# Residual block: gated recurrence, Fourier mixing and a convolutional gated feed-forward network

A Trainium2 kernel in Tile, and a series of changes to it. Each change is traced through the code, then its result is given.

`K.run` works through a recurrence, a Fourier mix, an output projection and a feed-forward part, with most matmul operands split into a high and a low `F32R` tile and multiplied as three products. `ffn` walks 22 blocks, each formed from seven Strassen-type products in four PSUM half-tiles, followed by a nine-tap convolution mainly on ScalarE and VectorE, `gelu`, and a GpSimd product in `glu` that goes to `G` in DRAM. `down` then runs seven phases over 11 pairs of blocks, keeping partial sums in the PSUM tiles `X` and `Y` and popping deferred `tasks` two per step from step 1 on. Large SBUF tiles take tags that `Slots` hands out and takes back, and small temporaries share the tags `ghi`, `graw`, `glo` and `rb` of the pool `gate`, which has `bufs=1`. Semaphores follow from the accesses to each tile, and a tile takes its slot after the last access to the tile that held it.

## The inputs

The reference program's inputs, by name, type and shape:

~~~text
x: float32 [1, 1024, 1024]
c: float32 [1, 1024]
ctx: float32 [1, 256, 1024]
c_ctx: float32 [1024]
mod_w: float32 [1, 1024, 6144]
mod_b: float32 [1, 6144]
norm1_g: float32 [1, 1024]
norm2_g: float32 [1, 1024]
w_in: float32 [1, 1024, 4608]
lru_conv_w: float32 [1, 4, 1024]
lru_conv_b: float32 [1, 1024]
lru_ga_w: float32 [1, 2, 8, 128, 128]
lru_ga_b: float32 [1, 2, 1024]
lru_gx_w: float32 [1, 2, 8, 128, 128]
lru_gx_b: float32 [1, 2, 1024]
lru_lambda: float32 [1, 2, 1024]
w_fourier: float32 [1, 512, 1024]
w_lru_out: float32 [1, 1024, 1024]
w_o: float32 [1, 1024, 1024]
ffn_w_up: float32 [1, 1024, 5632]
ffn_conv_w: float32 [1, 3, 3, 5632]
ffn_conv_b: float32 [1, 5632]
ffn_w_down: float32 [1, 2816, 1024]
final_g: float32 [1024]
~~~

## The kernel

This version passes the check below. Parts that the changes do not touch are left out, as marked.

~~~python
import math
from collections import deque
import numpy as np
import concourse.bass as bass
from concourse import mybir
F32 = mybir.dt.float32
F32R = mybir.dt.float32r
AF = mybir.ActivationFunctionType
OP = mybir.AluOpType
S, D, C = 1024, 1024, 256
KT = D // 128
GH, GW = 16, 64
FF = 2816
NP = FF // 128
EPS = 1e-6
N4, N5, N4B = 33, 12, 15
def rev(ap):
    step, n = ap.ap[-1]
    return bass.AP(tensor=ap.tensor, offset=ap.offset + step * (n - 1), ap=[ap.ap[0], [-step, n]])
class Slots:
    def __init__(self, tc, pool):
        self.tc, self.pool = tc, pool
        self.wide = tc.alloc_tile_pool(name="wide", bufs=1)
# ... lines 24 to 29 left out
    def narrow(self):
        assert len(self.f5) == N5
        self.wide.release()
        self.wide = self.tc.alloc_tile_pool(name="narrow", bufs=1, reuse_waits="tile")
        self.f5 = deque(f"c{i}" for i in range(N4B))
        self.since.update((x, self.n) for x in self.f5)
    def room(self):
        return len(self.f4)
    def room_all(self):
        return len(self.f4) + len(self.f5)
    def other(self, n):
        if not self.f4 or not self.f5:
            return not self.f4
        if self.f5[0][0] == "b":
            return len(self.f5) >= len(self.f4)
        return n <= 1024 and (len(self.f4) <= self.keep or self.since[self.f5[0]] < self.since[self.f4[0]])
    def get(self, shape, dt=F32, big=False, any_=False):
        if big or any_ and self.other(math.prod(shape[1:])):
            tag = self.f5.popleft()
        else:
            tag = self.f4.popleft()
        self.n += 1
        t = (self.pool if tag[0] == "a" else self.wide).tile(list(shape), dt, name=f"s{self.n}", tag=tag)
        self.tag[id(t)] = (tag, t)
        return t
    def free(self, *ts):
        for t in ts:
            tag, _ = self.tag.pop(id(t))
            (self.f4 if tag[0] == "a" else self.f5).append(tag)
            self.n += 1
            self.since[tag] = self.n
class Weight:
    def __init__(self, k, load, shape, scale=None, hi="act", lo="dve"):
        self.k, self._load, self.shape, self.scale = k, load, shape, scale
        self.hi_eng, self.lo_eng = hi, lo
        self.raw = self.hi = self.lo = None
    def load(self):
        self.raw = self.k.sl.get(self.shape, any_=self.k.any_)
        self._load(self.raw)
    def prep(self):
        if self.scale is not None:
            self.k.nc.gpsimd.tensor_tensor(self.raw, self.raw, self.scale(), op=OP.mult)
# ... lines 72 to 79 left out
    def done(self):
        self.k.sl.free(self.hi, self.lo)
        self.hi = self.lo = None
class K:
    def __init__(self, tc, pools, a):
        self.tc, self.nc = tc, tc.nc
        self.cp, self.sp, self.gp, self.dp = pools
        self.pp = tc.alloc_tile_pool(name="psum", bufs=1, space=bass.MemoryType.PSUM)
# ... lines 88 to 95 left out
    def copy(self, eng, out, in_):
        if eng == "act":
            self.nc.scalar.activation(out, in_, AF.Copy)
        elif eng == "dve":
            self.nc.vector.tensor_copy(out, in_)
        else:
            self.nc.gpsimd.tensor_scalar(out, in_, 1.0, None, op0=OP.mult)
    def sub(self, eng, out, a, b):
        (self.nc.vector if eng == "dve" else self.nc.gpsimd).tensor_tensor(out, a, b, op=OP.subtract)
    def big(self):
        return self.pp.tile([128, 1024], F32, name="big", tag="big", bufs=3)
    def sm(self):
        return self.pp.tile([128, 512], F32, name="sm", tag="sm", bufs=2)
# ... lines 109 to 125 left out
    def do_split(self):
        while self.np <= self.ns:
            self.q[self.np].prep()
            self.np += 1
        self.q[self.ns].split()
        self.ns += 1
# ... lines 132 to 152 left out
    def setup(self):
        nc, a = self.nc, self.a
        self.ident = self.cp.tile([128, 128], F32, name="ident")
# ... lines 156 to 158 left out
        self.sel = self.cp.tile([128, 32], F32, name="sel")
# ... lines 160 to 162 left out
        self.tiny = self.cp.tile([128, 1], F32, name="tiny")
        nc.vector.memset(self.tiny, 1e-30)
        self.eps = self.cp.tile([128, 1], F32, name="eps")
        nc.vector.memset(self.eps, EPS)
        self.dummy = self.cp.tile([128, 1], F32, name="dummy")
        def rows(ap):
            return ap.rearrange("(r p) -> r p", p=128)
# ... lines 170 to 184 left out
        for bi, b in enumerate(blocks):
# ... lines 186 to 190 left out
            if bi < 2:
                col = self.cp.tile([128, n], F32, name=f"par{bi}")
            elif bi == 2:
                self.rest = self.cp.tile([128, 512], F32, name="rest")
# ... lines 195 to 207 left out
    def par_load(self, i, eng, part=None):
        o = 0
        for n, (name, ap, r) in enumerate(self.bsrc[i]):
            if part in (None, n):
                eng.dma_start(self.blocks[i][0][o:o + r, :], ap)
            o += r
    def par_block(self, i):
        t, n, col = self.blocks[i]
        ps = self.sm()
        self.nc.tensor.transpose(ps[:, :n], t[:n, :], self.ident[:n, :n])
        self.nc.vector.tensor_copy(col, ps[:, :n])
        self.sl.free(t)
    def par_rest(self):
# ... lines 221 to 226 left out
        self.copy("act", self.rest[:, 0:o], ps[:, 0:o])
    def fcw(self, tap, tile):
        r = tap * 44 + tile
        return self.par["fcw"][r // 99][:, r % 99:r % 99 + 1]
    def silu(self):
        nc = self.nc
        self.s = self.cp.tile([128, KT, 32], F32, name="s")
# ... lines 234 to 237 left out
    def warm(self, f):
        self.nc.scalar.activation(self.dummy, self.tiny, f)
    def softplus(self):
# ... lines 241 to 243 left out
        t = [self.cp.tile([128, 16], F32, name=f"sp{i}") for i in range(4)]
        self.c4 = self.cp.tile([128, 16], F32, name="c4")
        self.cm8 = self.cp.tile([128, 16], F32, name="cm8")
# ... lines 247 to 263 left out
    def mod_row(self, q):
        row = self.sl.get([128, 1024], any_=True)
        src = self.a["mod_b"][0:1, q * 1024:(q + 1) * 1024]
        self.nc.sync.dma_start(row, bass.AP(tensor=src.tensor, offset=src.offset, ap=[[0, 128], [1, 1024]]))
        return row
# ... lines 269 to 313 left out
    def mod_mm(self, ts):
# ... lines 315 to 321 left out
        row = self.gp.tile([128, 512], F32, name="rowbuf", tag="rb")
# ... lines 323 to 325 left out
    def mod_cols(self, g, row):
# ... lines 327 to 333 left out
        def stream(v):
            t = self.cp.tile([128, 2, 2], F32, name=f"mc{g}{v}")
            nc.vector.tensor_tensor(t, pv[:, v], mb, op=OP.add)
            al = self.cp.tile([128, 2], F32, name=f"al{g}{v}")
# ... lines 338 to 340 left out
        return stream
    def mod_bcast(self, q, acc, h):
        nc = self.nc
        row = self.g1row if q == 2 else self.g2row
# ... lines 345 to 349 left out
    def mod_sums(self, q, acc, h):
        nc = self.nc
        if h == 0:
            self.cols = self.cp.tile([128, 8], F32, name=f"cols{q}")
# ... lines 354 to 360 left out
        if h:
# ... lines 362 to 364 left out
            else:
                self.a2 = self.cp.tile([128, 8], F32, name="a2")
                nc.vector.scalar_tensor_tensor(self.a2, t, 1.0, self.par["n2g"], op0=OP.add, op1=OP.mult)
    def rstd(self, ss):
# ... lines 369 to 372 left out
        r = self.cp.tile([128, n], F32, name=f"r{self.nr}")
        t = self.cp.tile([128, n], F32, name=f"t{self.nr}")
        nc.scalar.activation(t, ss, AF.Sqrt, bias=self.eps, scale=1.0 / D)
        def rest():
            v.tensor_scalar(ss, ss, 1.0 / D, EPS, op0=OP.mult, op1=OP.add)
            v.reciprocal(r, t)
# ... lines 379 to 389 left out
    def start(self):
# ... lines 391 to 406 left out
        ss = self.cp.tile([128, 10], F32, name="ss1")
        def squares(ts, t0):
            for i, x in enumerate(ts):
                junk = sl.get([128, 1024], any_=True)
                nc.scalar.activation(junk, x, AF.Square, accum_out=ss[:, t0 + i:t0 + i + 1])
                sl.free(junk)
# ... lines 413 to 450 left out
        self.hh, self.hl, self.ch, self.cl = [], [], [], []
        def norm(k, al, be):
            hi, lo = sl.get([128, S], F32R), sl.get([128, S], F32R)
            f = sl.get([128, S], any_=True)
            nc.scalar.activation(hi, xT[k], AF.Identity, bias=be, scale=al)
            nc.vector.tensor_scalar(f, xT[k], al, be, op0=OP.mult, op1=OP.add)
            self.sub("dve", lo, f, hi.bitcast(F32))
            sl.free(xT[k], f)
            self.hh.append(hi)
            self.hl.append(lo)
# ... lines 461 to 547 left out
    def gate_act(self, j, ps):
        self.sr[j] = self.sl.get([128, S], any_=self.any_)
        self.nc.scalar.activation(self.sr[j], ps, AF.Sigmoid)
# ... lines 551 to 556 left out
    def w_gate(self, j):
        nc, a = self.nc, self.a
        kk = self
        class G:
            small = True
            def load(s):
                s.raw = kk.gp.tile([128, 4, 128], F32, name="graw", tag="graw")
                nc.sync.dma_start(s.raw[:, 0:2, :], a["lru_ga_w"][0, :, j].rearrange("d p f -> p d f"))
                nc.sync.dma_start(s.raw[:, 2:4, :], a["lru_gx_w"][0, :, j].rearrange("d p f -> p d f"))
            def split(s):
                s.hi = kk.gp.tile([128, 4, 128], F32R, name="ghi", tag="ghi")
                s.lo = kk.gp.tile([128, 4, 128], F32R, name="glo", tag="glo")
                kk.copy("dve", s.hi, s.raw)
                kk.sub("dve", s.lo, s.raw, s.hi.bitcast(F32))
            def prep(s):
                pass
            def done(s):
                pass
        return G()
    def w_rows(self, ap, k, scale, lo="pool"):
        nc = self.nc
        w = Weight(self, lambda t: nc.sync.dma_start(t, ap[k * 128:(k + 1) * 128, :]), [128, 1024],
                   scale=scale, hi="act", lo=lo)
        w.small = False
        return w
    def plan(self):
        a = self.a
        win = a["w_in_b"]
        q = self.q
        LX, LY, GF, GR = 0, 1024, 2048, 3072
        mix = dict(hi="dve", lo="dve")
        q.append(self.w_cols(win, GR, hi="act", lo="pool"))
        q.append(self.w_cols(win, LX, hi="dve", lo="pool"))
        for j in range(8):
            q.append(self.w_cols(win, LX + 128 * (j + 1) if j < 7 else GR + 128,
                                 **(mix if j else dict(hi="act", lo="pool"))))
            q.append(self.w_gate(j))
            q.append(self.w_cols(win, LY + 128 * j, **mix))
        wr = a["w_lru_out_b"]
        for j in range(2, 12):
            if j < 8:
                q.append(self.w_cols(win, GR + 128 * j))
            if j >= 4:
                q.append(self.w_cols(wr, 128 * (j - 4)))
        for j in range(8):
            q.append(self.w_cols(win, GF + 128 * j, lo="pool" if j else "dve"))
        for k in range(8):
            q.append(self.w_rows(a["w_o"][0], k, None, "pool" if k % 2 else "dve"))
    def proj(self, w, ps, chunks=(0, 1), ks=range(KT)):
        return self.mm3([ps[:, c * 512:(c + 1) * 512] for c in chunks],
                        lambda k: w.hi[:, k, :], lambda k: w.lo[:, k, :],
                        lambda k, c: self.hh[k][:, chunks[c] * 512:(chunks[c] + 1) * 512],
                        lambda k, c: self.hl[k][:, chunks[c] * 512:(chunks[c] + 1) * 512], ks, 0 in ks, KT - 1 in ks)
# ... lines 610 to 635 left out
    def usplit(self, u):
        uh, ulo = [self.sl.get([128, C + S], F32R, big=True) for _ in range(2)]
        self.copy("act", uh, u)
        self.sub("dve", ulo, u, uh.bitcast(F32))
        return u, uh, ulo
# ... lines 641 to 675 left out
    def decay(self, j, RI, U):
# ... lines 677 to 685 left out
        U = self.usplit(U) if U is not None else None
# ... lines 687 to 706 left out
    def lru(self):
# ... lines 708 to 711 left out
        U = self.usplit(u)
        for j in range(8):
# ... lines 714 to 719 left out
            RI = self.gates(j, U)
# ... lines 721 to 768 left out
    def fold(self, k):
        nc, sl = self.nc, self.sl
        H, Q = 512, 256
# ... lines 772 to 775 left out
        e = self.gp.tile([128, H + 2], F32, name="fe", tag="ghi")
        o = self.gp.tile([128, H], F32, name="fo", tag="glo")
# ... lines 778 to 795 left out
    def fourier(self):
        nc, sl, a = self.nc, self.sl, self.a
        self.any_ = True
        H, Q = 512, 256
        sl.keep = 6
        tc_ = self.gp.tile([128, 128], F32, name="tc_", tag="graw")
        nc.sync.dma_start(tc_, a["tab_c"])
        self.ones = self.cp.tile([128, 128], F32R, name="ones")
        nc.vector.memset(self.ones.bitcast(F32), 1.0)
        self.mid = self.cp.tile([128, KT, 2], F32R, name="mid")
        wk = [sl.get([128, 1040], F32R, any_=True) for _ in range(2)]
        def views(w):
            return [w[:, 264 * i:264 * i + 264].rearrange("p (g c) -> p g c", g=4) for i in range(2)] + \
                   [w[:, 528 + 256 * i:784 + 256 * i].rearrange("p (g c) -> p g c", g=4) for i in range(2)]
# ... lines 810 to 813 left out
        def w_load(k):
            wraw[k] = self.gp.tile([128, 4, 128], F32, name="wraw", tag="rb")
            nc.scalar.dma_start(wraw[k], a["w_in_f"][k].rearrange("p (g r) -> p g r", g=4))
# ... lines 817 to 863 left out
        def step(*ks):
            for k in ks:
                next(folds[k])
# ... lines 867 to 874 left out
        V = []
        def evacuate():
            nonlocal vn, alt
            sl.free(*wk)
            vm.extend(self.gp.tile([2, 348], F32R, name="vm", tag=t) for t in ("ghi", "glo"))
            for x in vm:
                nc.gpsimd.memset(x[:, 252:].bitcast(F32), 0.0)
            alt = self.gp.tile([2, 258], F32R, name="alt", tag="rb")
# ... lines 883 to 911 left out
        def both(x):
            return bass.AP(tensor=x.tensor, offset=x.offset, ap=[x.ap[0], [65, 2], [128, 2], [1, 63]])
# ... lines 914 to 933 left out
        COLS = (0, 258), (258, 514), (514, 770), (770, 1026)
# ... lines 935 to 941 left out
        yc, ys = [], []
        def pair(t):
            def lhs(n, s):
                return V[t][s][:, n // 4, n % 4, :]
            ps, pt = self.big(), self.sm()
            outs = ps[0:126, 0:258], ps[0:126, H:H + Q], ps[0:126, H + Q:], pt[0:126, 0:Q]
            mids = [vm[i][:, 126 * t:126 * t + 126] for i in range(2)]
            for i, o in enumerate(outs):
                position(o, i, 126, lhs, None if i else mids)
            sl.free(*V[t])
            c, s = sl.get([128, 2, H + 2], F32R, any_=True), sl.get([128, 2, H], F32R, any_=True)
            nc.gpsimd.memset(c[:, :, H + 1:].bitcast(F32), 0.0)
            nc.gpsimd.memset(s[:, :, 0:1].bitcast(F32), 0.0)
            yc.append(c)
            ys.append(s)
            sets = []
            for i, (o, y) in enumerate(zip(outs, (c, c, s, s))):
                def at(x):
                    x = x[0:126, 0:H + (i == 0)]
                    return x[:, 1::2] if i % 2 else x[:, 2::2] if i else x[:, 0::2]
                n = (257, 256, 255, 256)[i]
                sets.append((at(y[:, 0]), at(y[:, 1]), o[:, 0:n]))
            for hi, lo, x in sets:
                self.copy("act", hi, x)
            for hi, lo, x in sets:
                nc.vector.tensor_tensor(lo, x, hi.bitcast(F32), op=OP.subtract)
# ... lines 968 to 1036 left out
        def fmm(j, od, ea, eb):
# ... lines 1038 to 1040 left out
            A, B = slice(0, Q), slice(Q, H + 2)
            calls = []
            for t in range(2):
                calls += [(od, oh[p, t, o], ys[t][p, 0]), (od, oh[p, t, o], ys[t][p, 1]), (od, ol[p, t, o], ys[t][p, 0])]
                for w, i in ((eh, 0), (eh, 1), (el, 0)):
                    calls += [(ea, w[p, t, o], yc[t][p, i, A]), (eb, w[p, t, o], yc[t][p, i, B])]
            n = slice(j * 128, j * 128 + 128)
            calls += [(ea, wn[:, n], yn[:, A]), (eb, wn[:, n], yn[:, B])]
            seen = set()
            for i, (x, w, y) in enumerate(calls):
                nc.tensor.matmul(x, w, y, start=id(x) not in seen, stop=id(x) not in [id(c[0]) for c in calls[i + 1:]])
                seen.add(id(x))
        def merge(j, ps, pb):
            od, ea, eb = ps[:, 0:H], ps[:, H:H + Q], pb
            f = sl.get([128, S], any_=True)
            e = self.gp.tile([128, H], F32, name="even", tag=("ghi", "glo")[j % 2])
# ... lines 1057 to 1063 left out
            sl.free(sf[j], self.m[j])
            def rest():
                if j % 2 == 0:
                    for c in range(2):
# ... lines 1068 to 1073 left out
                sl.free(f)
            return rest
        rest = None
        self.ws = []
        self.ahead(3, 1)
        for j in range(8):
# ... lines 1080 to 1083 left out
            if j == 7:
                sl.free(*yc, *ys, yn, wn, *wf[1][0], *wf[1][1])
            last, rest = rest, merge(j, ps, pb)
            if last is not None:
                last()
            if j in (0, 1):
                next(ww[1])
# ... lines 1091 to 1093 left out
            if j >= 3:
                n = 8 - len(self.ws)
                self.ws.append(self.use(min(4, n), min(4, n), 2))
                for f in self.omm(0, self.p0, [j - 3]):
                    f()
        rest()
    def omm(self, t, ps, ks=range(KT)):
        c, o = t // 4, (t % 4) * 128
# ... lines 1102 to 1106 left out
    def out_proj(self):
        nc, sl, a = self.nc, self.sl, self.a
        ws = self.ws
        while len(ws) < 8:
            k = len(ws)
            ws.append(self.use(nl=min(4, 8 - k), ns=min(2, 8 - k)))
        self.x1 = [self.dp.tile([128, 1024], F32, name=f"x1_{t}") for t in range(8)]
        x = {}
        def fetch():
            t = len(x)
            if t < 8:
                x[t] = sl.get([128, 1024], any_=True)
                nc.sync.dma_start(x[t], a["x"][0, t * 128:(t + 1) * 128, :])
        fetch()
        sl.keep = 0
        ss = self.cp.tile([128, 8], F32, name="ss2")
        xn = {}
        def post(t, ps):
# ... lines 1125 to 1128 left out
            r = self.rstd(ss[:, t:t + 1])
            def rest():
                nc.vector.tensor_scalar(n, x[t], r(), None, op0=OP.mult)
                nc.sync.dma_start(self.x1[t], x[t])
                sl.free(x[t])
            return rest
        self.B = {}
        f0 = {}
        def form(name):
            self.B[name] = [[sl.get([128, 2, 512], F32R, any_=True) for _ in range(2)] for _ in range(2)]
        def split(name, k, f, eng, hi=None):
            h, l = [self.B[name][i][k // 2][:, k % 2, :] for i in range(2)]
            if hi is None:
                self.copy("act", h, f)
            else:
                hi(h)
            self.sub(eng, l, f, h.bitcast(F32))
        def transposed(ps, c, k):
            for t in range(4):
                nc.tensor.transpose(ps[:, t * 128:(t + 1) * 128], xn[4 * c + t][:, k * 128:(k + 1) * 128], self.ident)
            return self.a2[:, k:k + 1], self.sh2[:, k:k + 1]
        def turn0(k):
# ... lines 1151 to 1161 left out
            split("B21" if k > 3 else "B11", kp, f, "dve",
                  lambda h: nc.scalar.activation(h, ps, AF.Identity, bias=sh, scale=sc))
            if k == KT - 1:
                sl.free(*[xn.pop(t) for t in range(4)])
        st = {}
        def turn1(kp, bank):
            for i, k in enumerate((kp, kp + 4)):
                sc, sh = transposed(bank[:, i * 512:i * 512 + 512], 1, k)
            if kp == 3:
                sl.free(*[xn.pop(t) for t in range(4, 8)])
        def scale1(kp, bank):
            st[kp] = sl.get([128, 2, 512], any_=True)
            for i, k in enumerate((kp, kp + 4)):
                nc.scalar.activation(st[kp][:, i], bank[:, i * 512:i * 512 + 512], AF.Identity,
                                     bias=self.sh2[:, k:k + 1], scale=self.a2[:, k:k + 1])
        def sums1(kp):
            f12, f22 = st[kp][:, 0], st[kp][:, 1]
            f11, f21 = f0[kp][:, 0], f0[kp][:, 1]
            t2 = self.gp.tile([128, 512], F32, name="t2", tag=("graw", "rb")[kp % 2])
# ... lines 1181 to 1191 left out
            def lows():
                for name, f, eng in parts:
                    h, l = [self.B[name][i][kp // 2][:, kp % 2, :] for i in range(2)]
                    self.sub(eng, l, f, h.bitcast(F32))
                sl.free(st.pop(kp), f0.pop(kp))
            return lows
        begun = [self.p0] + [self.big() for _ in range(2)]
        for t, ks in (1, range(5)), (0, [5]), (1, [5]), (2, range(6)):
            for f in self.omm(t, begun[t], ks):
                f()
        rest = []
        k = 0
        early = [lambda: self.up_sums(0), lambda: [self.up_split(0, q) for q in (0, 2)],
                 lambda: [self.up_load(1), self.up_split(0, 1)], lambda: self.up_split(0, 3),
                 lambda: self.up_sums(1), lambda: [self.up_split(1, q) for q in (0, 2)]]
        for t in range(8):
# ... lines 1208 to 1215 left out
            for i, f in enumerate(mm):
                f()
                if i == (5 if t < 3 else 17) and rest:
                    rest.pop()()
                if t in (5, 6) and i % 8 == 7 and i > 7 and k < KT:
                    turn0(k)
                    k += 1
                if t == 7 and i % 6 == 5:
                    ws[i // 6].done()
                    if i // 6 < len(early):
                        early[i // 6]()
            if t == 7:
                sl.free(*self.mh[1], *self.ml[1])
            rest.append(post(t, ps))
            if t == 7:
                sl.free(self.g1row)
                rest.pop()()
            if t == 3:
                sl.free(*self.mh[0], *self.ml[0])
            fetch()
        self.pp.release()
        self.pp = self.tc.alloc_tile_pool(name="psum2", bufs=1, space=bass.MemoryType.PSUM, reuse_waits="tile")
# ... lines 1238 to 1263 left out
    PRODUCTS = (("A11", "B11", "a0"), ("S2", "T2", "a1"), ("A12", "B21", "a0"), ("S1", "T1", "v1"),
                ("S4", "B22", "a1"), ("S3", "T3", "v0"), ("A22", "T4", "v0"))
    def up_load(self, n):
        sl, w = self.sl, self.a["ffn_w_up_b"]
        u = self.U[n] = {"w": {}}
        for name, b in (("rg", n), ("rv", NP + n)):
            u[name] = sl.get([128, 1024], any_=True)
            self.nc.sync.dma_start(u[name], w[b])
    def up_sums(self, n, which=(0, 1, 2)):
        p, u = self.nc.gpsimd, self.U[n]
        L, R = slice(0, 512), slice(512, 1024)
        rg, rv = u["rg"], u["rv"]
# ... lines 1276 to 1282 left out
    def up_split(self, n, i):
        sl, u = self.sl, self.U[n]
        L, R = slice(0, 512), slice(512, 1024)
# ... lines 1286 to 1292 left out
        if name == "A12":
            self.nc.gpsimd.tensor_tensor(src, src, u["x"][:, R], op=OP.subtract)
        if i == 5:
            sl.free(u["x"])
# ... lines 1297 to 1302 left out
    def up_banks(self, n):
        u = self.U[n]
        u["g"], u["v"] = [self.pp.tile([128, 1024], F32, name=x, tag="up", bufs=4) for x in ("ug", "uv")]
    def bank(self, n, b):
        t = self.U[n]["g" if b[0] == "a" else "v"]
        return t[:, 512:] if b[1] == "1" else t[:, 0:512]
    def up_touch(self, n, b):
        x = self.B["B11"][0][0][:, 0, :]
        self.nc.tensor.matmul(self.bank(n, b), x[:, 0:128], x, start=True, stop=True)
    def up_product(self, n, i):
        nc, u = self.nc, self.U[n]
        name, form, b = self.PRODUCTS[i]
        w, (bh, bl) = u["w"].pop(name), self.B[form]
        o = self.bank(n, b)
        fresh = i in (0, 3)
        for k in range(4):
            hi, lo = [w[:, j, k * 128:(k + 1) * 128] for j in range(2)]
            h, l = [x[k // 2][:, k % 2, :] for x in (bh, bl)]
            for m, (x, y) in enumerate(((hi, h), (hi, l), (lo, h))):
                first = fresh and k == 0 and m == 0
                nc.tensor.matmul(o, x, y, start=first, stop=k == 3 and m == 2, skip_group_check=not fresh)
        self.sl.free(w)
        if i == 0:
            self.copy("act", self.bank(n, "a1"), o)
        elif i == 1:
            self.copy("act", self.bank(n, "v0"), o)
        elif i == 3:
            u["p5"] = self.gp.tile([128, 512], F32, name="p5", tag="ghi")
            self.copy("act", u["p5"], o)
        elif i == 5:
            u["u3"] = self.gp.tile([128, 512], F32, name="u3", tag="glo")
            self.copy("act", u["u3"], o)
    def up_join(self, n, x):
        o, p = (self.bank(n, "a1"), self.U[n]["p5"]) if x == "g" else (self.bank(n, "v1"), self.U[n]["u3"])
        self.nc.vector.tensor_tensor(o, o, p, op=OP.add)
    def up_conv(self, n, x):
        u = self.U[n]
        u[x + "a"], u[x + "t"], u[x + "r"] = self.conv(u[x], n if x == "g" else NP + n, x == "v" and n < NP - 1)
    def conv(self, ps, ti, shared=False):
        nc = self.nc
        acc = self.sl.get([128, S], any_=True)
        nc.scalar.activation(acc, ps, AF.Identity, bias=self.par["fcb"][:, ti:ti + 1], scale=self.fcw(4, ti))
        a3 = acc.rearrange("p (y x) -> p y x", y=GH)
        p3 = ps.rearrange("p (y x) -> p y x", y=GH)
        taps, rest = deque(), None
        for dy in (-1, 0, 1):
            for dx in (-1, 0, 1):
                if dy == 0 and dx == 0:
                    continue
                y0, y1, x0, x1 = max(0, -dy), GH - max(0, dy), max(0, -dx), GW - max(0, dx)
                o = a3[:, y0:y1, x0:x1]
                i = p3[:, y0 + dy:y1 + dy, x0 + dx:x1 + dx]
                if shared and rest is None:
                    rest = []
                    h = (y1 - y0 + 1) // 2
                    for tag, e in (("graw", slice(0, h)), ("rb", slice(h, y1 - y0))):
                        m = self.gp.tile([128, 512], F32, name="m", tag=tag)
                        m = m[:, 0:(min(e.stop, y1 - y0) - e.start) * (x1 - x0)].rearrange("p (y x) -> p y x", x=x1 - x0)
                        nc.scalar.activation(m, i[:, e], AF.Copy, scale=self.fcw((dy + 1) * 3 + dx + 1, ti))
                        rest.append((o[:, e], m))
                    continue
                taps.append(lambda o=o, i=i, w=self.fcw((dy + 1) * 3 + dx + 1, ti):
                            nc.vector.scalar_tensor_tensor(o, i, w, o, op0=OP.mult, op1=OP.add))
        return acc, taps, rest
    def gelu(self, n):
        g = self.U[n]["ga"]
        self.nc.scalar.activation(g, g, AF.Gelu_apprx_tanh)
    def glu(self, n):
        nc, u = self.nc, self.U[n]
        nc.gpsimd.tensor_tensor(u["ga"], u["ga"], u["va"], op=OP.mult)
        self.sl.free(u["va"])
        nc.sync.dma_start(self.G[n], u["ga"])
        self.sl.free(u["ga"])
        del self.U[n]
    def taps(self, n, x, count):
        t = self.U[n][x]
        for _ in range(min(count, len(t))):
            t.popleft()()
    def ffn(self):
        sl = self.sl
        self.G = [self.dp.tile([128, 1024], F32, name=f"G{n}") for n in range(NP)]
        last = NP - 1
        todo = deque([(0, 4), (0, 5), (0, 6), (1, 1), (1, 3), (1, 4), (1, 5), (1, 6)])
        self.down_plan()
        for n in range(NP):
            if n > 1:
                self.up_banks(n)
            if n + 2 < NP and n:
                self.up_load(n + 2)
            for m, i in [(n, 0), (n - 1, 6)] + [(n, i) for i in range(1, 6)]:
                if m >= 0 and not (n < 2 and i in (0, 2)):
                    if n == 0 or n == 1 and todo:
                        for _ in range(2 if n == 0 else 1):
                            if todo:
                                self.up_split(*todo.popleft())
                    self.up_product(m, i)
                    if m == last:
                        self.up_free(i)
                if n == 0:
                    if i == 3:
                        self.up_load(2)
                    if i == 4:
                        self.up_join(0, "g")
                        self.up_conv(0, "g")
                    continue
                if n + 1 < NP:
                    if n == 1 and i == 0:
                        self.up_sums(2)
                    self.up_split(n + 1, i)
                if n + 2 < NP and i in (3, 4, 5):
                    self.up_sums(n + 2, [i - 3])
                if i == 0:
                    self.taps(n - 1, "gt", 8)
                elif i == 6:
                    self.up_conv(n - 1, "v")
                elif i == 2:
                    for o, m in self.U[n - 1]["vr"]:
                        self.nc.gpsimd.tensor_tensor(o, o, m, op=OP.add)
                    if n > 1:
                        self.glu(n - 2)
                elif i == 3:
                    self.taps(n - 1, "vt", 5)
                elif i == 4:
                    self.gelu(n - 1)
                    self.up_join(n, "g")
                    self.up_conv(n, "g")
                    self.taps(n - 1, "vt", 8)
            if n < last:
                self.up_join(n, "v")
        self.down()
    def up_free(self, i):
        for x in self.B[self.PRODUCTS[i][1]]:
            self.sl.free(*x)
        n = (2, 6, 4, 8, 8, 9, 9)[i]
        self.down_until(self.down_load, n)
        if i in (4, 5):
            for f in (self.down_hi, self.down_lo):
                self.down_until(f, i - 2)
    DOWN = (1, 2, 6, 7, 5, 4, 3)
    def down_plan(self):
        self.st, self.wd, self.ge, self.t2, self.ready, self.halves = {}, {}, {}, {}, {}, {}
        self.spare = None
        self.S2 = [self.dp.tile([128, 512], F32, name=f"S2_{i}") for i in range(11)]
        self.steps = [(p, i) for p in self.DOWN for i in range(11)]
        self.at = dict.fromkeys((self.down_load, self.down_sums, self.down_hi, self.down_lo), 0)
    def half(self):
        if self.spare is None:
            t = self.sl.get([128, 2, 512], any_=True)
            self.spare = t
# ... lines 1452 to 1454 left out
    def free_half(self, h):
        t = h[1]
        self.halves[id(t)] = self.halves.get(id(t), 0) + 1
        if self.halves[id(t)] == 2:
            del self.halves[id(t)]
            self.sl.free(t)
    def down_until(self, f, s):
        while self.at[f] < min(s, len(self.steps)):
            f(self.at[f], *self.steps[self.at[f]])
            self.at[f] += 1
    def down_weight(self, i, odd):
        w = self.wd[i, odd] = self.sl.get([128, 1024], any_=True)
        k = 2 * i + odd
        self.nc.sync.dma_start(w, self.a["ffn_w_down"][0][k * 128:(k + 1) * 128, :])
    def down_load(self, s, p, i):
        q = self.nc.sync
        L, R = slice(0, 512), slice(512, 1024)
        if p == 1:
            if (i, 0) not in self.wd:
                self.down_weight(i, 0)
            self.ge[i] = self.sl.get([128, 1024], any_=True)
            q.dma_start(self.ge[i], self.G[2 * i])
        elif p == 2:
            self.down_weight(i, 1)
        if p in (2, 6, 5, 4):
            self.st[s] = self.half()
            q.dma_start(self.st[s][0], self.G[2 * i + 1][:, L if p == 2 else R])
        elif p == 3:
            t = self.st[s] = self.sl.get([128, 1024], any_=True)
            q.dma_start(t[:, L], self.G[2 * i + 1][:, L])
            q.dma_start(t[:, R], self.S2[i])
    def down_sums(self, s, p, i):
        v = self.nc.vector
        L, R = slice(0, 512), slice(512, 1024)
        e, o, g = self.wd.get((i, 0)), self.wd.get((i, 1)), self.ge.get(i)
        if p == 2:
            v.tensor_tensor(g[:, L], g[:, L], g[:, R], op=OP.subtract)
            v.tensor_tensor(e[:, L], e[:, R], e[:, L], op=OP.subtract)
        elif p == 6:
            x = self.st[s][0]
            v.tensor_tensor(x, x, g[:, L], op=OP.subtract)
# ... lines 1496 to 1498 left out
            v.tensor_tensor(o[:, L], o[:, L], t[0], op=OP.subtract)
        elif p == 7:
            v.tensor_tensor(e[:, R], o[:, R], e[:, R], op=OP.subtract)
        elif p == 5:
            h = self.st.pop(s)
            v.tensor_tensor(g[:, R], g[:, R], h[0], op=OP.add)
            self.free_half(h)
        elif p == 3:
            x = self.st[s]
            v.tensor_tensor(x[:, L], x[:, L], x[:, R], op=OP.subtract)
    def factors(self, s, p, i):
        L, R = slice(0, 512), slice(512, 1024)
# ... lines 1511 to 1514 left out
    def down_hi(self, s, p, i):
        self.ready[s] = [self.sl.get([128, 2, 512], F32R, any_=True) for _ in range(2)]
        for t, f in zip(self.ready[s], self.factors(s, p, i)):
            self.copy("act", t[:, 0], f)
    def down_lo(self, s, p, i):
        for t, f, eng in zip(self.ready[s], self.factors(s, p, i), ["pool" if p == 1 and i < 9 else "dve"] * 2):
            self.sub(eng, t[:, 1], f, t[:, 0].bitcast(F32))
        if p in (2, 6, 4):
# ... lines 1523 to 1529 left out
    def down(self):
        nc, sl, a = self.nc, self.sl, self.a
        v, g = nc.vector, nc.gpsimd
        last = NP - 1
        H = slice(0, 512), slice(512, 1024)
        y = {}
        sq = self.cp.tile([128, 16], F32, name="sq")
        ss = self.cp.tile([128, 8], F32, name="ss3")
        tags = ("ghi", "graw", "glo", "rb")
        tasks = deque()
        c11 = [None] * 4
        u = w = p5 = fg = None
        def temp(j):
            return self.gp.tile([128, 512], F32, name="r", tag=tags[j])
        def fetch(t):
            y[t] = sl.get([128, 1024], any_=True)
            nc.sync.dma_start(y[t], self.x1[t])
        def pair():
            return [sl.get([128, 2, 512], any_=True) for _ in range(2)]
        def at(x, j):
            return x[j // 2][:, j % 2]
        def square(t, d, j):
            nc.scalar.activation(temp(j), y[t][:, H[d]], AF.Square, accum_out=sq[:, 2 * t + d:2 * t + d + 1])
        def norm(t):
            v.tensor_scalar(ss[:, t:t + 1], sq[:, 2 * t:2 * t + 1], sq[:, 2 * t + 1:2 * t + 2], None, op0=OP.add)
            r = self.rstd(ss[:, t:t + 1])()
            v.scalar_tensor_tensor(y[t], y[t], r, fg, op0=OP.mult, op1=OP.mult)
            nc.sync.dma_start(a["out"][0, t * 128:(t + 1) * 128, :], y[t])
        def mm(s, bank, js, first, end, check=False):
            fa, fb = self.ready[s]
            for j in js:
                hi, lo = [fa[:, x, j * 128:(j + 1) * 128] for x in range(2)]
                for m, (x, z) in enumerate(((hi, fb[:, 0]), (hi, fb[:, 1]), (lo, fb[:, 0]))):
                    nc.tensor.matmul(bank[j], x, z, start=first and m == 0, stop=end and m == 2, skip_group_check=not check)
        def banks():
            t = [self.pp.tile([128, 1024], F32, name="dn", tag="up", bufs=4) for _ in range(2)]
            return [t[j // 2][:, H[j % 2]] for j in range(4)]
        s = 0
        X = Y = None
        for p in self.DOWN:
            if p in (1, 5):
                X = banks()
            bank = Y if p in (6, 7, 4) else X
            for i in range(11):
                if p == 1:
                    if i == 1:
                        self.up_product(last, 6)
                        self.up_free(6)
                        self.up_join(last, "v")
                        self.up_conv(last, "v")
                    if i == 2:
                        self.glu(last - 1)
                    if i < 9:
                        self.taps(last, "gt" if i < 4 else "vt", 2 if i < 8 else 8)
                    if i == 5:
                        self.gelu(last)
                    if i == 9:
                        self.glu(last)
                        self.warm(AF.Sqrt)
                self.down_until(self.down_load, s + 6)
                self.down_until(self.down_sums, s + 5)
                self.down_until(self.down_hi, s + (4 if p != 3 else 5))
                self.down_until(self.down_lo, s + (3 if p != 3 else 4))
                if p == 5 and i in (5, 6, 7, 8):
                    fetch(i - 5)
                if p == 4 and i in (0, 1, 2, 3):
                    fetch(4 + i)
                for _ in range(2 if i else 0):
                    if tasks:
                        tasks.popleft()()
                if p == 3 and i == 7:
                    for f in (self.down_hi, self.down_lo):
                        self.down_until(f, len(self.steps))
                    while tasks:
                        tasks.popleft()()
                    for j in range(4):
                        for q in range(4):
                            mm(s + q, X, [j], False, q == 3)
                    for q in range(4):
                        sl.free(*self.ready.pop(s + q))
                    break
                mm(s, bank, range(4), i == 0 and p in (1, 5), i == 10, p in (1, 5))
                sl.free(*self.ready.pop(s))
                s += 1
            while tasks:
                tasks.popleft()()
            if p == 1:
                Y = banks()
                for j in range(4):
                    self.copy("act", Y[j], X[j])
            elif p == 6:
                u = pair()
                for j in range(4):
                    self.copy("act", at(u, j), Y[j])
                for j in range(4):
                    c11[j] = temp(j)
                    tasks.append(lambda j=j, b=X[j]: v.tensor_tensor(c11[j], b, self.g2row[:, H[0]], op=OP.mult))
            elif p == 7:
                def begin():
                    nonlocal w
                    w = pair()
                tasks += [lambda: None] * 4 + [begin]
                for j in range(4):
                    tasks.append(lambda j=j, b=Y[j]: self.copy("act", at(w, j), b))
                for j in range(4):
                    tasks.append(lambda j=j: v.tensor_tensor(at(u, j), at(u, j), self.g2row[:, H[1]], op=OP.mult))
            elif p == 5:
                fg = sl.get([128, 1024], any_=True)
                src = a["final_g"]
                nc.sync.dma_start(fg, bass.AP(tensor=src.tensor, offset=src.offset, ap=[[0, 128], [1, 1024]]))
                for j in range(4):
                    def c22(j=j, b=X[j]):
                        v.tensor_tensor(at(w, j), b, at(w, j), op=OP.add)
                        v.tensor_tensor(at(w, j), at(w, j), self.g2row[:, H[1]], op=OP.mult)
                    tasks.append(c22)
                for j in range(4):
                    def c1(j=j):
                        v.tensor_tensor(y[j][:, H[0]], y[j][:, H[0]], c11[j], op=OP.add)
                        v.tensor_tensor(y[j][:, H[1]], y[j][:, H[1]], at(u, j), op=OP.add)
                        square(j, 0, j)
                    tasks.append(c1)
                for j in range(4):
                    def c2(j=j):
                        v.tensor_tensor(y[4 + j][:, H[1]], y[4 + j][:, H[1]], at(w, j), op=OP.add)
                        square(4 + j, 1, j)
                    tasks.append(c2)
            elif p == 4:
                r = [temp(j) for j in range(4)]
                for j in range(4):
                    tasks.append(lambda j=j, b=Y[j]: v.tensor_tensor(r[j], b, self.g2row[:, H[0]], op=OP.mult))
                for j in range(4):
                    def c21(j=j):
                        v.tensor_tensor(y[4 + j][:, H[0]], y[4 + j][:, H[0]], r[j], op=OP.add)
                        square(4 + j, 0, j)
                    tasks.append(c21)
                for j in range(4):
                    tasks.append(lambda j=j: norm(4 + j))
        for j in range(5):
            if j < 4:
                r = temp(j)
                v.tensor_tensor(r, X[j], self.g2row[:, H[1]], op=OP.mult)
                v.tensor_tensor(y[j][:, H[1]], y[j][:, H[1]], r, op=OP.add)
                square(j, 1, j)
            if j:
                norm(j - 1)
    def run(self):
        self.plan()
        self.start()
        self.lru()
        self.lru_out()
        self.fourier()
        self.out_proj()
        self.ffn()
def build(tc, a):
    with tc.tile_pool(name="const", bufs=1) as cp, tc.tile_pool(name="slots", bufs=1) as sp, \
            tc.tile_pool(name="gate", bufs=1) as gp, \
            tc.tile_pool(name="scratch", bufs=1, space=bass.MemoryType.DRAM) as dp, tc.manual_schedule():
        k = K(tc, (cp, sp, gp, dp), a)
        k.run()
        k.pp.release()
        k.sl.wide.release()
_INS = ['x', 'c', 'ctx', 'c_ctx', 'mod_b', 'norm1_g', 'norm2_g', 'lru_conv_w', 'lru_conv_b',
        'lru_ga_w', 'lru_ga_b', 'lru_gx_w', 'lru_gx_b', 'lru_lambda', 'w_o',
        'ffn_conv_w', 'ffn_conv_b', 'ffn_w_down', 'final_g']
_OUT = ((1, 1024, 1024), 'float32')
# ... lines 1695 to 1707 left out
def _blocks(w):
    return np.ascontiguousarray(w.reshape(8, 128, -1, 128).transpose(2, 1, 0, 3)).reshape(-1, 128, 1024)
# ... lines 1710 to 1724 left out
def kernel(**inputs):
    import concourse.bacc as _bacc
    import concourse.tile as _tile
    from concourse.bass_utils import run_bass_kernel_spmd as _run
    nc = _bacc.Bacc("TRN2", target_bir_lowering=False, num_devices=1)
    arrays, a = {}, {}
    data = {n: np.ascontiguousarray(inputs[n]) for n in _INS}
    data.update(_layout(inputs))
    data.update(_tables())
    for name, v in data.items():
        arrays[f"in_{name}_dram"] = v
        a[name] = nc.dram_tensor(f"in_{name}_dram", v.shape, mybir.dt.from_np(v.dtype), kind="ExternalInput").ap()
    a["out"] = nc.dram_tensor("out_0_dram", _OUT[0], F32, kind="ExternalOutput").ap()
# ... lines 1738 to 1742 left out
~~~

## The check

Each version is built for the chip and then run in the instruction-level simulator with its race detector on. The run must end, and the outputs must be finite and agree with the reference within bounds. A version can fail by a data race (a PSUM bank conflict among them), a semaphore race, a deadlock, NaN or inf, wrong values, a read of memory that it has not written, or a refusal by the build. The simulator fills memory that was never written with NaN and refuses most reads of bytes that still belong to an earlier tile. Tile gives a tile its slot at its first write; tiles of one tag take their slots in the order in which the code first writes them, while other ready work may be reordered; a deadlock over slots is found when the kernel is built.

## Change 1, to the kernel above

~~~diff
--- before.py
+++ after.py
@@ -1327,24 +1327,24 @@
         elif i == 1:
             self.copy("act", self.bank(n, "v0"), o)
         elif i == 3:
-            u["p5"] = self.gp.tile([128, 512], F32, name="p5", tag="ghi")
+            u["p5"] = self.gp.tile([128, 512], F32, name="p5", tag=("ghi", "graw")[n % 2])
             self.copy("act", u["p5"], o)
         elif i == 5:
-            u["u3"] = self.gp.tile([128, 512], F32, name="u3", tag="glo")
+            u["u3"] = self.gp.tile([128, 512], F32, name="u3", tag=("glo", "rb")[n % 2])
             self.copy("act", u["u3"], o)
     def up_join(self, n, x):
         o, p = (self.bank(n, "a1"), self.U[n]["p5"]) if x == "g" else (self.bank(n, "v1"), self.U[n]["u3"])
         self.nc.vector.tensor_tensor(o, o, p, op=OP.add)
     def up_conv(self, n, x):
         u = self.U[n]
-        u[x + "a"], u[x + "t"], u[x + "r"] = self.conv(u[x], n if x == "g" else NP + n, x == "v" and n < NP - 1)
-    def conv(self, ps, ti, shared=False):
+        u[x + "a"], u[x + "t"] = self.conv(u[x], n if x == "g" else NP + n)
+    def conv(self, ps, ti):
         nc = self.nc
         acc = self.sl.get([128, S], any_=True)
         nc.scalar.activation(acc, ps, AF.Identity, bias=self.par["fcb"][:, ti:ti + 1], scale=self.fcw(4, ti))
         a3 = acc.rearrange("p (y x) -> p y x", y=GH)
         p3 = ps.rearrange("p (y x) -> p y x", y=GH)
-        taps, rest = deque(), None
+        taps = deque()
         for dy in (-1, 0, 1):
             for dx in (-1, 0, 1):
                 if dy == 0 and dx == 0:
@@ -1352,18 +1352,9 @@
                 y0, y1, x0, x1 = max(0, -dy), GH - max(0, dy), max(0, -dx), GW - max(0, dx)
                 o = a3[:, y0:y1, x0:x1]
                 i = p3[:, y0 + dy:y1 + dy, x0 + dx:x1 + dx]
-                if shared and rest is None:
-                    rest = []
-                    h = (y1 - y0 + 1) // 2
-                    for tag, e in (("graw", slice(0, h)), ("rb", slice(h, y1 - y0))):
-                        m = self.gp.tile([128, 512], F32, name="m", tag=tag)
-                        m = m[:, 0:(min(e.stop, y1 - y0) - e.start) * (x1 - x0)].rearrange("p (y x) -> p y x", x=x1 - x0)
-                        nc.scalar.activation(m, i[:, e], AF.Copy, scale=self.fcw((dy + 1) * 3 + dx + 1, ti))
-                        rest.append((o[:, e], m))
-                    continue
                 taps.append(lambda o=o, i=i, w=self.fcw((dy + 1) * 3 + dx + 1, ti):
                             nc.vector.scalar_tensor_tensor(o, i, w, o, op0=OP.mult, op1=OP.add))
-        return acc, taps, rest
+        return acc, taps
     def gelu(self, n):
         g = self.U[n]["ga"]
         self.nc.scalar.activation(g, g, AF.Gelu_apprx_tanh)
@@ -1415,11 +1406,8 @@
                     self.taps(n - 1, "gt", 8)
                 elif i == 6:
                     self.up_conv(n - 1, "v")
-                elif i == 2:
-                    for o, m in self.U[n - 1]["vr"]:
-                        self.nc.gpsimd.tensor_tensor(o, o, m, op=OP.add)
-                    if n > 1:
-                        self.glu(n - 2)
+                elif i == 2 and n > 1:
+                    self.glu(n - 2)
                 elif i == 3:
                     self.taps(n - 1, "vt", 5)
                 elif i == 4:
~~~

The change alternates `p5` between `ghi` and `graw` and `u3` between `glo` and `rb` by block parity, and puts the first value tap, formerly split between ScalarE and GpSimd, among the VectorE taps. Two things are to be checked: whether each tile in these four tags has its last read before the tag's next write, and whether all eight `vt` taps reach `va` before `glu` reads it.

`up_product(n, 3)` writes `p5`, and `up_join(n, "g")` reads it at `i == 4` of the same iteration. `up_product(n, 5)` writes `u3`; `up_join(n, "v")` reads it at the end of iteration `n`, or for block 21 at step 1 of phase 1. Parity gives each tag to every second block, so the next write in `ffn` belongs to block `n + 2`. The `m` tiles that used `graw` and `rb` are removed, and `temp` is first called in `down` after phase 6. One slot per tag is enough, because each last read precedes the next write.

`conv` now skips only `dy == 0 and dx == 0`, which leaves 8 taps, and `conv` returns two values, which `up_conv` unpacks. `self.taps(n - 1, "vt", 5)` runs five at `i == 3`, and `i == 4` runs the other three. `glu` takes that block one iteration later, at `i == 2`, or for block 20 at step 2 of phase 1. For block 21, steps 4 to 7 run two taps each, and `glu(last)` stands at step 9. All eight taps are in `va` before the multiplication.

Verdict: it passes the check.

Result: the version passed the check.

## Change 2, on top of change 1

~~~diff
--- before.py
+++ after.py
@@ -1567,14 +1567,14 @@
                         self.up_conv(last, "v")
                     if i == 2:
                         self.glu(last - 1)
-                    if i < 9:
-                        self.taps(last, "gt" if i < 4 else "vt", 2 if i < 8 else 8)
+                        self.taps(last, "gt", 1)
+                    self.taps(last, "gt" if i < 5 else "vt", 2 if i < 9 else 8)
                     if i == 5:
                         self.gelu(last)
-                    if i == 9:
+                    if i == 10:
                         self.glu(last)
                         self.warm(AF.Sqrt)
-                self.down_until(self.down_load, s + 6)
+                self.down_until(self.down_load, s + 6 if p != 1 or i > 2 else s + 4)
                 self.down_until(self.down_sums, s + 5)
                 self.down_until(self.down_hi, s + (4 if p != 3 else 5))
                 self.down_until(self.down_lo, s + (3 if p != 3 else 4))
~~~

The change respaces the last block's taps over phase 1, moves `glu(last)` from step 9 to step 10, and lowers the early `down_load` bound to `s + 4`. Two things are to be checked: whether `sl` has a tag for every `get` made before `glu(last)` frees its two, and whether all `gt` taps precede `gelu(last)` and all `vt` taps precede `glu(last)`.

`up_free(5)` of block 21 uses `n` = 9, so `down_load` already stands at 9 when `down` begins. The bounds 4, 5 and 6 of steps 0 to 2 start no load, and neither would 6, 7 and 8. What changes is that `ga` and `va` are held through step 9. The tags there are at most 22 for even weights and `ge`, 4 odd weights, 4 halves, 8 for `ready` of entries 9 to 12, and these 2, which is 40. At the first step of phase 6 the version it starts from holds 33 `wd` and `ge` tiles, which `down_sums` still reads in phases 7 and 5, and 8 for `ready`, which is 41. Every `get` at step 9 therefore finds a tag.

`gt` holds 8 taps. Steps 0 to 3 run 2, 2, 1 + 2 and the last 1, and `gelu(last)` follows at step 5. `up_conv` fills `vt` with 8 at step 1; steps 5 to 8 run two each, before `glu(last)` at step 10. `G[21]` is first loaded by entry 21, at `s` = 16, after that write.

Verdict: it passes the check.

Result: the version passed the check.

## Change 3, to the kernel above

~~~diff
--- before.py
+++ after.py
@@ -1369,6 +1369,9 @@
         self.nc.scalar.activation(g, g, AF.Gelu_apprx_tanh)
     def glu(self, n):
         nc, u = self.nc, self.U[n]
+        if u["vr"] is not None:
+            for o, m in u["vr"]:
+                nc.gpsimd.tensor_tensor(o, o, m, op=OP.add)
         nc.gpsimd.tensor_tensor(u["ga"], u["ga"], u["va"], op=OP.mult)
         self.sl.free(u["va"])
         nc.sync.dma_start(self.G[n], u["ga"])
@@ -1415,11 +1418,8 @@
                     self.taps(n - 1, "gt", 8)
                 elif i == 6:
                     self.up_conv(n - 1, "v")
-                elif i == 2:
-                    for o, m in self.U[n - 1]["vr"]:
-                        self.nc.gpsimd.tensor_tensor(o, o, m, op=OP.add)
-                    if n > 1:
-                        self.glu(n - 2)
+                elif i == 2 and n > 1:
+                    self.glu(n - 2)
                 elif i == 3:
                     self.taps(n - 1, "vt", 5)
                 elif i == 4:
~~~

The change moves the GpSimd additions of the `vr` products from the `i == 2` step of `ffn` into `glu`, which handles that block one iteration later, or in `down` for block 20. Two things are to be checked: whether each `m` tile in `graw` and `rb` is read before the next `up_conv` needs its slot, and whether `va` holds all its taps when `glu` multiplies it into `ga`.

The pool `gate` has `bufs=1`, so `graw` has one slot. In iteration 1, at `i == 6`, `up_conv(0, "v")` writes the two `m` tiles of block 0 into `graw` and `rb`. Their reader is now the loop in `glu(0)`, which `ffn` calls as `self.glu(n - 2)` at `i == 2` of iteration 2.

Iteration 2 visits (2, 0), (1, 6), (2, 1), (2, 2). At (1, 6) `up_conv(1, "v")` makes ScalarE write a new `m` into `graw`, whose one slot block 0 still holds. That slot is released only after the GpSimd addition in `glu(0)`, at (2, 2). All of it is built under `tc.manual_schedule()`, each engine in the code's order: on GpSimd that addition stands behind the subtraction of `up_split(3, 1)`, which needs a ScalarE copy placed behind the write, so the write waits for a read that cannot run before it. Nothing can release the slot, and the build stops. `rb` has the same circle, but `graw` is written first.

At the second place, `va` gets 7 taps at `i == 3` and `i == 4`, 5 + 2, and the eighth product ahead of `op=OP.mult`. Its sum would be complete, but the schedule never reaches it.

Verdict: it deadlocks.

Result: the version deadlocked.

~~~text
DeadlockException: Deadlock detected!
Tile m_6080 (needed by I-6081, InstActivation from kernel.py::1361) is waiting for a slot of tag 'graw' of pool 'gate' (bufs=1); all of that tag's slots are held by m_5944.
If the tiles on a line above must be live at the same time, raise bufs= for their tag or give some of them another tag.
  line 1738, in kernel: with _tile.TileContext(nc) as tc:
~~~

## Change 4, on top of change 1

~~~diff
--- before.py
+++ after.py
@@ -1557,13 +1557,14 @@
         for p in self.DOWN:
             if p in (1, 5):
                 X = banks()
+            if p == 6:
+                X, bank = X, Y
             bank = Y if p in (6, 7, 4) else X
             for i in range(11):
                 if p == 1:
-                    if i == 1:
+                    if i == 0:
                         self.up_product(last, 6)
                         self.up_free(6)
-                        self.up_join(last, "v")
                         self.up_conv(last, "v")
                     if i == 2:
                         self.glu(last - 1)
~~~

The change runs the last block's product 6, `up_free(6)` and `up_conv` at step 0 instead of step 1, deletes `up_join(last, "v")` there, and adds an assignment to `X` and `bank` for phase 6. Two things are to be checked: whether `bank(last, "v1")` holds its complete sum when `up_conv` reads it, and whether the tiles that `up_free(6)` frees have no later reader.

`fresh = i in (0, 3)` lets product 3 start `bank(last, "v1")`, which is `t[:, 512:]` of `u["v"]`. After product 5 ScalarE copies the sum in `v0` into `u["u3"]`, and `up_join(n, "v")` adds that tile to `v1`. `ffn` makes this call under `if n < last:`, so block 21 depended on the call in `down`, which the diff deletes. At step 0 product 6 completes `v0`, and `up_conv(last, "v")` then reads all 1024 columns. Columns 0 to 511 are right; columns 512 to 1023 hold product 3 alone, without the three products summed in `u3`.

`up_free(6)` frees the four tiles of `T4`, which `PRODUCTS` names only in entry 6, and the call to product 6 of the last block stands directly before it. No reader follows, so that place holds. `X, bank = X, Y` keeps `X`, and the next line gives `bank` the same `Y` in phase 6.

The half-built columns are finite. They pass through the convolution and `glu(last)` into `G[21]`, 128 of the 2816 contracted channels, and make the output wrong from token 448 on, because the taps at `dy` = 1 carry row 8 of the grid into row 7.

Verdict: it gives wrong values.

Result: the version gave wrong values.

~~~text
output 0 (1, 1024, 1024): relative error 1.674e-01 (under 2e-2 is asked for); farthest at (0, 933, 643): -6.782176971435547 for -15.758358001708984
~~~
